# A change to a kernel

A Trainium2 kernel in raw Bass. Each change is traced through the code before it is run; then its result is given, and at the end why.

## The inputs

From the reference program:

~~~python
D_MODEL = 1024
BATCH = 1
SEQ = 128
DEPTH = 2
DEC_BATCH = 1
DEC_SEQ = 1024
PAST_LEN = 128
GRID_W = 64
N_MIXERS = 2
EXPAND = 2
D_INNER = EXPAND * D_MODEL
N_HEADS = 8
HEAD_DIM = D_INNER // (2 * N_HEADS)
V_DIM = 2 * HEAD_DIM
AXIS_DIM = HEAD_DIM // 2
ROPE_BASE = 10000.0
N_FOURIER_GROUPS = 8
FOURIER_GROUP_DIM = D_INNER // N_FOURIER_GROUPS
N_FOURIER_LAYERS = (DEPTH + 1) // 2
N_ATTN_LAYERS = DEPTH // 2
Q_BLOCK = 128
EPS = 1e-6
LAMBDA_STD = 0.1
kernel_name = 'hybrid_fnet_diffattn_dit_step'
_drawn_inputs = setup_inputs
def setup_inputs(seed: int = 0) -> dict:
    key = jax.random.key(seed)
    ks = jax.random.split(key, 19)
    nrm = jax.random.normal
    f32 = jnp.float32
    return {
        'x_prompt': nrm(ks[0], (BATCH, SEQ, D_MODEL), f32),
        'x_sample': nrm(ks[1], (DEC_BATCH, DEC_SEQ, D_MODEL), f32),
        'cache_k': nrm(ks[2], (DEC_BATCH, N_ATTN_LAYERS, PAST_LEN, N_HEADS, 2 * HEAD_DIM), f32),
        'cache_v': nrm(ks[3], (DEC_BATCH, N_ATTN_LAYERS, PAST_LEN, N_HEADS, V_DIM), f32),
        'c': nrm(ks[4], (DEC_BATCH, D_MODEL), f32),
        'c_ctx': nrm(ks[5], (D_MODEL,), f32),
        'norm_g': 1.0 + 0.01 * nrm(ks[6], (DEPTH, D_MODEL), f32),
        'w_ada': 0.5 * D_MODEL ** -0.5 * nrm(ks[7], (DEPTH, D_MODEL, 3 * D_MODEL), f32),
        'b_ada': 0.01 * nrm(ks[8], (DEPTH, 3 * D_MODEL), f32),
        'w_in_fourier': D_MODEL ** -0.5 * nrm(ks[9], (N_FOURIER_LAYERS, D_MODEL, 2 * D_INNER), f32),
        'w_out_fourier': D_INNER ** -0.5 * nrm(ks[10], (N_FOURIER_LAYERS, D_INNER, D_MODEL), f32),
        'w_in_attn': D_MODEL ** -0.5 * nrm(ks[11], (N_ATTN_LAYERS, D_MODEL, 4 * D_INNER), f32),
        'w_out_attn': D_INNER ** -0.5 * nrm(ks[12], (N_ATTN_LAYERS, D_INNER, D_MODEL), f32),
        'lam_q1': LAMBDA_STD * nrm(ks[13], (N_ATTN_LAYERS, HEAD_DIM), f32),
        'lam_k1': LAMBDA_STD * nrm(ks[14], (N_ATTN_LAYERS, HEAD_DIM), f32),
        'lam_q2': LAMBDA_STD * nrm(ks[15], (N_ATTN_LAYERS, HEAD_DIM), f32),
        'lam_k2': LAMBDA_STD * nrm(ks[16], (N_ATTN_LAYERS, HEAD_DIM), f32),
        'subln_g': 1.0 + 0.01 * nrm(ks[17], (N_ATTN_LAYERS, V_DIM), f32),
        'final_norm_g': 1.0 + 0.01 * nrm(ks[18], (D_MODEL,), f32),
    }
def setup_inputs(seed=0):
    import zlib
    import numpy as np
    out = dict(_drawn_inputs(seed))
    spreads = {}
    factors = {'cache_k': 7.531,
     'cache_v': 6.55,
     'norm_g': 5.907,
     'b_ada': 4.032,
     'lam_q1': 64.0,
     'lam_k1': 64.0,
     'lam_q2': 7.231,
     'lam_k2': 7.907,
     'subln_g': 63.831,
     'final_norm_g': 32.638}
    for name, (base, spread) in spreads.items():
        noise = np.random.default_rng([zlib.crc32(name.encode()), seed]).standard_normal(out[name].shape)
        drawn = base * np.exp(spread * noise) if base else spread * noise
        out[name] = __import__('jax').numpy.asarray(drawn.astype(out[name].dtype))
    for name, factor in factors.items():
        out[name] = (out[name] * factor).astype(out[name].dtype)
    return out
~~~

## The kernel

This version passes the check below. Parts that the changes do not touch are left out, as marked.

~~~python
import math
from contextlib import ExitStack
import numpy as np
import concourse.bass as bass
from concourse import mybir
F32 = mybir.dt.float32
F32R = mybir.dt.float32r
ALU = mybir.AluOpType
ACT = mybir.ActivationFunctionType
AX = mybir.AxisListType
P = 128
D = 1024
DT = D // P
NS = 1024
NP = 128
T = NS + NP
CH = 384
NCH = T // CH
TT = T // P
H = 8
E = 2048
ET = E // P
UC = 256
# ... lines 24 to 26 left out
QUAD = 4 * P
HIGH = 168448
SLOTS = 578
# ... lines 30 to 35 left out
BANK = 512
def split3(ap):
    return ap.rearrange("p (a b) -> p a b", a=NCH)
def passes(w_hi, w_lo, x_hi, x_lo):
    return ((w_hi, x_hi), (w_hi, x_lo), (w_lo, x_hi))
# ... lines 41 to 44 left out
    def close_stage(self, nc):
        for semaphore in self.semaphores:
            nc.gpsimd.sem_clear(semaphore)
        for semaphore in self.cleared:
            nc.release_semaphore(semaphore)
        self.semaphores, self.cleared = [], self.semaphores
class InverseRms:
    def __init__(self, sh, sem, ps, name, first, stop, sum_bank, banks):
        self.sh, self.ps, self.first, self.stop, self.sum_bank, self.banks = sh, ps, first, stop, sum_bank, banks
        self.summed, self.rooted, self.inverted, self.spread, self.done = (
            sem(f"{name}_rms_{n}") for n in ("summed", "rooted", "inverted", "spread", "done"))
# ... lines 56 to 82 left out
    def __init__(self, nc, sh, q_d, k_d, past_k, v_d, past_v, g_d, y_d):
        self.q_d, self.k_d, self.past_k, self.g_d, self.y_d = q_d, k_d, past_k, g_d, y_d
        self.v_d, self.past_v = v_d, past_v
        self.q, self.k, at = [], [], sh.base
        for s in range(2):
            for what, size, into in (("q", NS, self.q), ("k", KEYS, self.k)):
                pair = []
                for part in ("hi", "lo"):
                    pair.append(nc.alloc_sbuf_tensor_at(f"a_{what}{s}_{part}", [P, 2, size], F32R, offset=at))
                    at += 4 * 2 * size
                into.append(pair)
        self.end = at
        self.arrived = [[nc.alloc_semaphore(f"a_qk_in{s}{half}") for half in range(2)] for s in range(2)]
        self.v = [[nc.alloc_sbuf_tensor_at(f"a_v{s}_{part}", [P, TT, UC], F32R, offset=sh.base + at + 4 * TT * UC * p)
                   for p, part in enumerate(("hi", "lo"))] for s, at in enumerate((125952, 88064))]
        self.v_arrived = [nc.alloc_semaphore(f"a_v_in{s}") for s in range(2)]
    def load(self, eng, n, s, half):
        arrived = self.arrived[s][half]
        for part in range(2):
            q, k = self.q[s][part][:, half, :].bitcast(F32), self.k[s][part][:, half, :].bitcast(F32)
            eng.dma_start(q, self.q_d[part][n, half][:, 0:NS]).then_inc(arrived, 16)
            eng.dma_start(k[:, 0:NS], self.k_d[part][n, half][:, 0:NS]).then_inc(arrived, 16)
            eng.dma_start(k[:, NS:KEYS], self.past_k[part][n, half]).then_inc(arrived, 16)
# ... lines 106 to 110 left out
class ProjectTiles:
    def __init__(self, nc, sh, w_src):
        def tile(name, shape, offset, dt=F32R):
            return nc.alloc_sbuf_tensor_at(f"p1_{name}", shape, dt, offset=sh.base + offset)
        self.w_src = w_src
        self.x = tile("x", [P, DT, 2 * CH], 49152, F32)
        self.x_late = tile("x_late", [P, DT, CH], 155648, F32)
        self.late_lo = tile("late_lo", [P, DT, CH], 155648)
        self.late_hi = tile("late_hi", [P, DT, CH], 167936)
        at = {(0, 1): (73728, 79872), (0, 0): (86016, 104448), (1, 0): (92160, 110592), (1, 1): (98304, 116736)}
        self.quarter = {key: tuple(tile(f"h{key[0]}{key[1]}_{part}", [P, DT // 2, CH], offset)
                                   for part, offset in zip(("hi", "lo"), offsets)) for key, offsets in at.items()}
        self.w_raw = tile("w_raw", [P, 2, DT * UC], 122880, F32)
        self.w = [[tile(f"w{s}_{part}", [P, DT, UC], offset + 8192 * k) for k, part in enumerate(("hi", "lo"))]
                  for s, offset in enumerate((139264, 49152))]
        self.x_in = [nc.alloc_semaphore(f"p1_x_in{c}") for c in range(NCH)]
        self.t_done, self.h_hi_done, self.h_lo_done = (nc.alloc_semaphore(f"p1_{n}") for n in ("t_done", "h_hi_done", "h_lo_done"))
        self.t_summed = nc.alloc_semaphore("p1_t_summed")
        self.raw_in = [nc.alloc_semaphore(f"p1_raw_in{s}") for s in range(2)]
        self.w_hi_done, self.w_lo_done = (nc.alloc_semaphore(f"p1_{n}") for n in ("w_hi_done", "w_lo_done"))
# ... lines 131 to 142 left out
    def load_w(self, eng, n):
        eng.dma_start(self.w_raw[:, n % 2, :], self.w_src[n]).then_inc(self.raw_in[n % 2], 16)
# ... lines 145 to 155 left out
class OutTiles:
    NR = 4
    AHEAD_D, LATE_D = (slice(0, 5), slice(7, 8)), slice(5, 7)
    def __init__(self, nc, sh, layer):
        def tile(name, shape, offset):
            return nc.alloc_sbuf_tensor_at(f"o{layer}_{name}", shape, F32, offset=sh.base + offset)
        self.y_raw = tile("y_raw", [P, self.NR, CH], 180224)
        self.w_raw = tile("w_raw", [P, 2, D], 186368)
        early = tile("x_early", [P, 6, CH], 194560)
        late = tile("x_late", [P, 2, CH], 186368)
        self.x = [early[:, d, :] for d in range(6)] + [late[:, d, :] for d in range(2)]
        self.sq = tile("sq", [P, CH], 203776)
        self.y_in = [nc.alloc_semaphore(f"o{layer}_y_in{s}") for s in range(self.NR)]
        self.w_in = [nc.alloc_semaphore(f"o{layer}_w_in{s}") for s in range(2)]
        self.x_out = [nc.alloc_semaphore(f"o{layer}_x_out{d}") for d in range(DT)]
    def begin(self, nc, sh, layer):
# ... lines 172 to 176 left out
        self.w_hi_done, self.w_lo_done, self.y_hi_done, self.y_lo_done = (
            nc.alloc_semaphore(f"o{layer}_{n}") for n in ("w_hi_done", "w_lo_done", "y_hi_done", "y_lo_done"))
# ... lines 179 to 182 left out
    def w_hi(self, act, e, ds=slice(0, DT)):
        act.wait_ge(self.w_in[e % 2], 16 * (e // 2 + 1))
        act.copy(self.w[:, ds, 0, e, :], self.raw(e, ds)).then_inc(self.w_hi_done, 1)
    def w_lo(self, dve, e, ds=slice(0, DT)):
# ... lines 187 to 198 left out
    def first_y_hi(self, act, e):
        act.wait_ge(self.y_in[e % self.NR], 16)
        act.copy(self.y_hi[:, e, :], self.y_raw[:, e % self.NR, :]).then_inc(self.y_hi_done, 1)
# ... lines 202 to 205 left out
    def load_y(self, eng, y_src, k, c, e):
        eng.dma_start(self.y_raw[:, k % self.NR, :], y_src[e][:, c * CH:(c + 1) * CH]).then_inc(self.y_in[k % self.NR], 16)
    def load_w(self, eng, w_src, e):
        eng.dma_start(self.w_raw[:, e % 2, :], w_src[e]).then_inc(self.w_in[e % 2], 16)
    def load(self, eng, y_src, w_src):
        for e in range(self.NR):
            self.load_y(eng, y_src, e, 0, e)
            if e < 2:
# ... lines 214 to 222 stand in the diff
        d, odd = k % DT, k // DT
        return self.x[:, d, SLOTS * odd:SLOTS * (odd + 1)]
    def load_w(self, eng, w_u, j, q, d):
        eng.dma_start(self.w_raw[:, j % 3].rearrange("p a b -> p (a b)"), w_u[q, d]).then_inc(self.raw_in[j % 3], 16)
def modulated_gate(nc, sh, fold, x_in, cond, w_ada, b_ada, norm_g, lam_in, subln, final_g, ident, w_src, g_d, w_u):
    with ExitStack() as ctx:
        def at(name, shape, offset, dt=F32):
            return nc.alloc_sbuf_tensor_at(f"g_{name}", shape, dt, offset=sh.base + offset)
        def sem(name):
            return sh.own(nc.alloc_semaphore(f"g_{name}"))
# ... lines 233 to 236 left out
        rows = at("rows", [4, 2 * D], 74752)
        cond4 = at("cond4", [P, DT, 4], 148704, F32R)
        h_hi = at("h_hi", [P, DT, T + 2], 0, F32R)
        wada = at("wada", [P, 3, D], 36928)
        h_lo = at("h_lo", [P, DT, T + 2], 53408, F32R)
        w_raw = at("w_raw", [P, 2, DT * UC], 90336)
        w_hi = at("w_hi", [P, 2, DT, UC], 106720, F32R)
        w_lo = at("w_lo", [P, 2, DT, UC], 123104, F32R)
        stage = at("stage", [P, 2, T], 139488)
        sums = at("sums", [P, 8 * DT], 148704)
        cnd = at("cond", [P, DT, 2], 148960)
        lam4, lam2, elam = at("lam4", [P, 4], 149024), at("lam2", [P, 2], 149056), at("elam", [P, 2], 149088)
        x = fold.x
        first = at("first", [P, 2, 514], 49280)
        rest = at("rest", [P, 2, SLOTS - 512], 149120)
# ... lines 252 to 258 stand in the diff
        x_tile_in = [sem(f"x_in{k}") for k in range(DT)]
        silu_done = sem("silu_done")
# ... lines 261 to 266 stand in the diff
        scaled = [sem(f"scaled{s}") for s in range(2)]
        mod_turned = sem("mod_turned")
        mod_biased = sem("mod_biased")
# ... lines 270 to 274 left out
        rms_summed, rms_rooted, rms_inverted, rms_spread, rms_done = (
            sem(f"rms_{n}") for n in ("summed", "rooted", "inverted", "spread", "done"))
# ... lines 277 to 281 left out
        raw_in = [sem(f"raw_in{s}") for s in range(2)]
        hi_ready = [sem(f"hi_ready{s}") for s in range(2)]
        lo_ready = [sem(f"lo_ready{s}") for s in range(2)]
        proj_done = sem("proj_done")
# ... lines 286 to 290 left out
        summed = sem("summed")
        biased = sem("biased")
        modulated = sem("modulated")
# ... lines 294 to 301 left out
        SUM_UNITS = (3, 6)
        PER = DT
        GROUPS = len(SUM_UNITS) * PER
# ... lines 305 to 314 left out
        def _(sp):
# ... lines 316 to 320 left out
            for k in range(1, DT):
                sp.dma_start(wada0[:, k, :], w_ada[0, k][:, 0:2 * D]).then_inc(wada0_in[k], 16)
            sp.dma_start(w_raw[:, 0, :], w_src[0]).then_inc(raw_in[0], 16)
            for k in range(DT):
                sp.dma_start(x[:, k, 0:T], x_in[k]).then_inc(x_tile_in[k], 16)
            sp.dma_start(w_raw[:, 1, :], w_src[1]).then_inc(raw_in[1], 16)
            def load_wada(r):
                p, row, half = wada_part(r)
                layer, third = (1, half) if p == 0 else (1 - half, 2)
                sp.dma_start(wada[:, r % 3, :], w_ada[layer, row][:, third * D:(third + 1) * D]).then_inc(wada_in[r % 3], 16)
# ... lines 331 to 333 left out
            for n in range(H):
                if n + 2 < H:
                    sp.wait_ge(lo_ready[n % 2], n // 2 + 1)
                    sp.dma_start(w_raw[:, n % 2, :], w_src[n + 2]).then_inc(raw_in[n % 2], 16)
                for b, ranges in enumerate((ROWS0, ROWS1)):
                    for r in ranges[n]:
# ... lines 340 to 348 stand in the diff
        @block.tensor
        def _(pe):
            pe.wait_ge(ones_set, 2)
            pe.wait_ge(cond_split, 1)
            for k in range(DT):
                for q in range(NQ):
                    if q % 2 == 0:
                        pe.wait_ge(row_hi, 2 * k + q // 2 + 1)
                    pe.matmul(ps[0:4, q, :], cond4[:, k, :], wada0_hi[k % 2][:, q * BANK:(q + 1) * BANK],
                              start=(k == 0), stop=False, skip_group_check=True)
                for q in range(NQ):
                    if q % 2 == 0:
                        pe.wait_ge(row_lo, 2 * k + q // 2 + 1)
# ... lines 362 to 373 left out
            def square_sums():
                pe.wait_ge(ss_step, DT)
                for t in range(TT):
                    mm = pe.matmul(ps[:, SUMS, t:t + 1], sh.ss[:, t * P:(t + 1) * P], sh.ones[:, 0:1],
                                   start=(t == 0), stop=True, skip_group_check=True)
                mm.then_inc(rms_summed, 1)
# ... lines 380 to 405 left out
            def first_products(b, d):
                pe.wait_ge(*((first_lo, 1) if d < 4 else (lo_ready[0], 1)))
                pe.wait_ge(h_lo_done, d + 1)
                for j, (a, xv) in enumerate(operands(0, b, d)):
                    for c in range(NCH):
                        mm = product(0, b, d, j, c, a, xv)
                if d == DT - 1:
                    mm.then_inc(proj_done, 1)
# ... lines 414 to 426 stand in the diff
                s = n % 2
                pe.wait_ge(lo_ready[s], n // 2 + 1)
                for b in range(2):
                    pe.wait_ge(scaled[b], n)
                    for d in range(DT):
                        for j, (a, xv) in enumerate(operands(s, b, d)):
                            for c in range(NCH):
                                mm = product(n, b, d, j, c, a, xv)
                        if d == DT - 1:
# ... lines 436 to 441 stand in the diff
            act.activation(sh.cond[:], cnd[:], ACT.Silu).then_inc(silu_done, 1)
            def square(k):
# ... lines 444 to 448 left out
            act.copy(cond4[:, :, 0:2], sh.cond[:, :, :]).then_inc(cond_hi_done, 1)
            for k in range(DT):
# ... lines 451 to 453 left out
                for half in range(2):
                    cols = slice(half * D, (half + 1) * D)
                    act.copy(wada0_hi[k % 2][:, cols], wada0[:, k, cols]).then_inc(row_hi, 1)
# ... lines 457 to 459 left out
            def split_hi(n):
                act.wait_ge(raw_in[n % 2], 16 * (n // 2) + 16)
# ... lines 462 to 470 left out
            for d in range(DT):
# ... lines 472 to 475 left out
                if d == 0:
                    act.copy(h_hi[:, :, T:T + 2], sh.mod[:, 0, 0:DT, :]).then_inc(shift_split, 1)
# ... lines 478 to 481 left out
            act.activation(sh.rms[:, :], ps[:, SUMS, 0:TT], ACT.Sqrt, bias=sh.eps[:, 0:1],
                           scale=1.0 / D).then_inc(rms_rooted, 1)
            for c in range(NCH):
                act.wait_ge(rms_spread, c + 1)
                act.copy(sh.ss[:, c * CH:(c + 1) * CH], ps[:, SPREAD[c], 0:CH]).then_inc(rms_done, 1)
            for n in range(H):
                if 1 <= n < H - 1:
                    split_hi(n + 1)
                for d in NORMS[n - 1] if n > 0 else ():
                    act.wait_ge(t_done, d + 1)
                    for tok, m in PIECES:
# ... lines 493 to 498 stand in the diff
                    op.then_inc(drained[b], 1)
        @block.vector
        def _(dve):
            dve.wait_ge(small_in, 16 * 6)
            dve.tensor_tensor(lam2[:, :], lam4[:, 0:4:2], lam4[:, 1:4:2], ALU.mult).then_inc(lam_prod, 1)
            dve.tensor_scalar(sh.subln[:, :], sh.subln[:, :], 1.0 - LAM_INIT, None, ALU.mult).then_inc(subln_done, 1)
            def add_square(k):
# ... lines 506 to 508 left out
                else:
                    dve.wait_ge(ss_step, k)
                    dve.tensor_tensor(sh.ss[:, :], sh.ss[:, :], sq[:, k % 2, :], ALU.add).then_inc(ss_step, 1)
# ... lines 512 to 517 left out
            dve.tensor_tensor(cond4[:, :, 2:4], sh.cond[:, :, :], cond4[:, :, 0:2].bitcast(F32), ALU.subtract).then_inc(cond_split, 1)
# ... lines 519 to 558 left out
            def scale(n, b):
# ... lines 560 to 592 left out
            def settle():
                dve.wait_ge(fold_step, steps[0])
            def fold_tile(d):
# ... lines 596 to 606 left out
                settle()
                step(dve.tensor_copy(first[:, 1, 256:257], first[:, 1, 128:129]))
                step(dve.tensor_copy(rest[:, 0, 0:1], first[:, 0, 128:129]))
                settle()
                for odd, (sign, other) in enumerate(signs):
                    two = fold.rows(DT * odd + d)
                    up = first[:, odd, :].rearrange("p (a b) -> p a b", b=257)[:, :, 0:P]
                    down = first[:, odd, 1:513].rearrange("p (a b) -> p a b", b=256)[:, :, 255:127:-1]
# ... lines 615 to 620 stand in the diff
                weigh(r)
            dve.wait_ge(rms_rooted, 1)
            dve.reciprocal(sh.rms[:, :], sh.rms[:, :]).then_inc(rms_inverted, 1)
            dve.wait_ge(lam_exp, 1)
            dve.scalar_tensor_tensor(sh.neg_lam[:, :], elam[:, 1:2], -LAM_INIT, elam[:, 0:1],
                                     ALU.add, ALU.subtract).then_inc(lam_done, 1)
# ... lines 627 to 633 left out
            for n in range(1, H):
                if n in SUM_UNITS:
                    for k in range(PER):
                        add_up(PER * SUM_UNITS.index(n) + k)
# ... lines 638 to 640 left out
                    for d in NORMS[n]:
                        norm(d)
                for r in ROWS0[n]:
# ... lines 644 to 667 stand in the diff
            pool.memset(sh.eps[:, :], EPS).then_inc(ones_set, 1)
def project(nc, sh, tiles, x_src, x_stored, rope, out, kept_d, past, ahead, heads):
    LAYER = 1
# ... lines 671 to 674 left out
    def made(n, event):
        return 1 + int(event == "late1") if n == 0 else 2 + len(EVENTS) * (n - 1) + EVENTS.index(event) + 1
# ... lines 677 to 680 left out
    def summed(n, event):
# ... lines 682 to 688 left out
    with ExitStack() as ctx:
        def at(name, shape, offset, dt=F32):
            return nc.alloc_sbuf_tensor_at(f"p1_{name}", shape, dt, offset=sh.base + offset)
        def sem(name):
            return sh.own(nc.alloc_semaphore(f"p1_{name}"))
# ... lines 694 to 719 left out
        ps = ctx.enter_context(nc.psum_tensor("p1_ps", [P, 8, BANK], F32))
# ... lines 721 to 733 left out
        raw_in = [sh.own(semaphore) for semaphore in tiles.raw_in]
        w_hi_done, w_lo_done = sh.own(tiles.w_hi_done), sh.own(tiles.w_lo_done)
# ... lines 736 to 740 left out
        proj_done = sem("proj_done")
# ... lines 742 to 748 left out
        lit, scaled = sem("lit"), sem("scaled")
# ... lines 750 to 756 left out
            sem(f"own_{n}") for n in ("hi", "lo", "multiplied", "squared", "logged", "rooted", "factor", "scaled",
                                      "back", "gated"))
# ... lines 759 to 1222 left out
                    dve.tensor_scalar(x, x, out["scale"][:, b:b + 1], None, ALU.mult).then_inc(scaled, 1)
# ... lines 1224 to 1321 left out
def fourier_mix(nc, sh, fold, w_u, w_ny, g_d, y_d, dft_tok, dft_chan, ahead):
    with ExitStack() as ctx:
# ... lines 1324 to 1328 left out
        def own(name, shape, dt=F32):
            offset = (free[0] + 31) // 32 * 32
            free[0] = offset + size(shape)
            return at(name, shape, dt, offset), offset
        def sem(name):
            return sh.own(nc.alloc_semaphore(f"f_{name}"))
        TILE5 = 5
        REST = SLOTS - 4 * P
        hp_hi, hp_at = own("hp_hi", [P, DT, SLOTS], F32R)
        hp_lo, _ = own("hp_lo", [P, DT, SLOTS], F32R)
        free[0] += size([P, 3, 2, QUAD])
        w_raw = fold.w_raw
        w_sum, _ = own("w_sum", [P, 2, QUAD])
        w_hi, _ = own("w_hi", [P, 3, QUAD], F32R)
        w_lo, _ = own("w_lo", [P, 3, QUAD], F32R)
        free[0] += 8768
        hm_hi, hm_at = own("hm_hi", [P, DT, SLOTS], F32R)
        hm_lo, _ = own("hm_lo", [P, DT, SLOTS], F32R)
        u_hi, u_lo, u_at = [], [], []
        for q in range(2):
            for name, into in (("u_hi", u_hi), ("u_lo", u_lo)):
                tile, offset = own(f"{name}{q}", [P, 2, TILE5, QUAD], F32R)
# ... lines 1351 to 1359 left out
        def aliased(name, shape, dt=F32):
            offset = (late[0] + 31) // 32 * 32
# ... lines 1362 to 1372 left out
        an_hi = aliased("an_hi", [P, SPEC], F32R)
        an_lo = aliased("an_lo", [P, SPEC], F32R)
# ... lines 1375 to 1381 stand in the diff
        zeroed = sem("zeroed")
        gate_step = sem("gate_step")
        fold_hi = sem("fold_hi")
        fold_lo = sem("fold_lo")
        w_summed = sem("w_summed")
        w_hi_done = sem("w_hi_done")
        w_lo_done = sem("w_lo_done")
        chunk_done = sem("chunk_done")
# ... lines 1390 to 1407 left out
        sh.heads_stored = [(semaphore, 16 * H // 2) for semaphore in y_out]
        for semaphore in fold.stored:
            sh.own(semaphore)
        BLOCKS = [(0, 0), (0, 1), (1, 1), (1, 0)]
        CHUNKS = len(BLOCKS) * DT
# ... lines 1413 to 1415 left out
        def token_tile(t):
            return slice(t * P, min((t + 1) * P, SLOTS))
        def rows(t):
            return P if t < 4 else REST
# ... lines 1420 to 1422 left out
        for name, width in (("e0", EVEN), ("e1", EVEN), ("e4", 324), ("e2", 256), ("e3", 256),
                            ("o0", EVEN), ("o1", EVEN), ("o4", 66), ("o2", 256), ("o3", 256)):
# ... lines 1425 to 1436 stand in the diff
        count = 0
        for n in UNITS:
# ... lines 1439 to 1442 left out
        def spectrum_at(part):
            return (slice(0, 324), slice(324, SPEC))[part]
        def width(what, part):
            return 324 if part == 0 else 256
        @block.sync
# ... lines 1448 to 1457 stand in the diff
                    sp.dma_start(tok_raw[:, :], dft_tok).then_inc(tok_in, 16)
                    sp.dma_start(chan_raw[:, :], dft_chan).then_inc(chan_in, 16)
# ... lines 1460 to 1464 left out
            for semaphore in fold.stored:
# ... lines 1466 to 1472 left out
            for n in range(H):
# ... lines 1474 to 1481 left out
                sp.dma_start(y_d[n], y[:, s]).then_inc(y_out[s], 16)
                if n + 3 < H:
# ... lines 1484 to 1504 stand in the diff
                    mm.then_inc(chunk_done, 1)
            pe.wait_ge(ny_split, 2)
            pe.wait_ge(bank_lo, BANKS - 8 + 3)
            for d in range(DT):
                for p, (a, x) in enumerate(passes(ny_hi[:, d, :], ny_lo[:, d, :], hp_hi[:, d, :], hp_lo[:, d, :])):
# ... lines 1510 to 1520 left out
            def tokens(n):
                q, at_col = n // 4, (n % 4) * P
                for k, (what, part) in enumerate(pieces(n)):
# ... lines 1524 to 1528 left out
                    for m, name in enumerate(order):
                        t = int(name[1])
                        if n == H:
                            hi, lo = (x[0:rows(t), t, :] for x in (un_hi, un_lo))
                        else:
                            hi, lo = (x[q][0:rows(t), what == "B", t, at_col:at_col + P] for x in (u_hi, u_lo))
# ... lines 1535 to 1540 left out
            def spectra(n):
# ... lines 1542 to 1551 left out
                for near in range(2):
                    bank = 3 + 2 * s + near
                    for m in range(2):
                        for p, (a, tile) in enumerate(passes(chan_hi[:, near + 2 * m, :], chan_lo[:, near + 2 * m, :], ab_hi, ab_lo)):
                            for half, x in enumerate(moving(tile, m, near)):
                                pe.matmul(ps[:, bank, 256 * half:256 * half + 256], a, x,
                                          start=(m == 0 and p == 0 and half == 0), stop=(m == 1 and p == 2),
                                          skip_group_check=True)
# ... lines 1560 to 1577 left out
        def _(pool):
            pool.memset(un_hi[:].bitcast(F32), 0.0).then_inc(zeroed, 1)
            pool.memset(un_lo[:].bitcast(F32), 0.0).then_inc(zeroed, 1)
# ... lines 1581 to 1588 stand in the diff
                h_hi = (hp_hi, hm_hi)[k // DT]
                act.copy(h_hi[:, k % DT, :], fold.rows(k)).then_inc(fold_hi, 1)
            def drain(bank):
                b, t = bank // TILE5, bank % TILE5
# ... lines 1593 to 1602 stand in the diff
                rows_hi(DT + d)
                weights_hi(DT + d + 1)
                if d == 0:
                    for semaphore in fold.stored:
# ... lines 1607 to 1609 left out
            for j in range(2 * DT, CHUNKS):
                if j + 1 < CHUNKS:
# ... lines 1612 to 1616 left out
            act.copy(tok_hi[:, :], tok_raw[:, :]).then_inc(const_hi, 1)
            act.wait_ge(chan_in, 16)
            act.copy(chan_hi[:].rearrange("p a b -> p (a b)"), chan_raw[:, :]).then_inc(const_hi, 1)
# ... lines 1620 to 1630 left out
            def spectrum_hi(n):
                for k, (what, part) in enumerate(pieces(n)):
# ... lines 1633 to 1640 left out
                    act.copy(into, ps[0:held, piece % 3, 0:wide]).then_inc(spec_hi, 1)
# ... lines 1642 to 1646 left out
        def _(dve):
            done = [0]
            def step(op):
                done[0] += 1
                op.then_inc(gate_step, 1)
            def settle():
# ... lines 1653 to 1670 stand in the diff
                b, t = bank // TILE5, bank % TILE5
                q, odd = BLOCKS[b]
# ... lines 1673 to 1682 stand in the diff
                              ny_hi[:].rearrange("p d g -> p (d g)").bitcast(F32), ALU.subtract).then_inc(ny_split, 1)
            for d in range(DT):
                weights_sum(DT + d + 1)
                weights_lo(DT + d)
                rows_lo(DT + d)
# ... lines 1688 to 1690 left out
            for j in range(2 * DT, CHUNKS):
# ... lines 1692 to 1710 left out
            def spectrum_lo(n, k):
# ... lines 1712 to 1715 left out
                if n == H:
                    into, hi, held = an_lo[0:H, span], an_hi[0:H, span], H
                else:
                    held = P - (what == "B")
                    into, hi = (x[0:held, n % 2, int(what == "B"), span] for x in (ab_lo, ab_hi))
# ... lines 1721 to 1768 left out
def out_project(nc, sh, layer, y_src, w_src, x_src, x_dst, tiles, stored, y_out=None, following=None):
    with ExitStack() as ctx:
        def at(name, shape, offset, dt=F32):
            return nc.alloc_sbuf_tensor_at(f"o{layer}_{name}", shape, dt, offset=sh.base + offset)
        def sem(name):
            return sh.own(nc.alloc_semaphore(f"o{layer}_{name}"))
# ... lines 1775 to 1777 left out
        AHEAD = (0, 2)[layer]
# ... lines 1779 to 1783 left out
        w_raw, y_raw, x, sq, NR = tiles.w_raw, tiles.y_raw, tiles.x, tiles.sq, tiles.NR
        ps = ctx.enter_context(nc.psum_tensor(f"o{layer}_ps", [P, 8, BANK], F32))
# ... lines 1786 to 1792 left out
        w_hi_done, w_lo_done, y_hi_done, y_lo_done = (
            sh.own(semaphore) for semaphore in (tiles.w_hi_done, tiles.w_lo_done, tiles.y_hi_done, tiles.y_lo_done))
# ... lines 1795 to 1800 left out
        early_rms = InverseRms(sh, sem, ps, "early", 0, 2 * NCH, 6, (5, 7))
# ... lines 1802 to 2072 left out
def attention(nc, sh, keys_in, g_d, y_d, ahead, following):
    with ExitStack() as ctx:
        def sb(name, shape, dt=F32):
            return ctx.enter_context(nc.sbuf_tensor(f"a_{name}", shape, dt))
        def sem(name):
            return sh.own(nc.alloc_semaphore(f"a_{name}"))
        q, k, v = keys_in.q, keys_in.k, keys_in.v
        def at(name, shape, offset, dt=F32):
# ... lines 2081 to 2089 left out
        ps = ctx.enter_context(nc.psum_tensor("a_ps", [P, 8, BANK], F32))
# ... lines 2091 to 2116 left out
        GROUPS = [(0, 1, 2, 3), (4, 5, 6, 7), (8,)]
# ... lines 2118 to 2384 left out
def build(nc, a):
    with ExitStack() as ctx:
        sh = Shared()
        sh.semaphores, sh.cleared = [], []
        def sb(name, shape):
            return ctx.enter_context(nc.sbuf_tensor(name, shape, F32))
        sh.ones = sb("ones", [P, P])
        sh.cond = sb("cond_silu", [P, DT, 2])
        sh.bias = sb("ada_bias", [P, 2, 3 * DT, 2])
        sh.norm_g = sb("norm_g_cols", [P, 2, DT, 2])
        sh.ident = sb("ident", [P, P])
        sh.rms = sb("rms", [P, TT])
        sh.eps = sb("eps", [P, 1])
        sh.mod = sb("mod", [P, 2, 3 * DT, 2])
        sh.ss = sb("ss", [P, T])
        sh.neg_lam = sb("neg_lam", [P, 1])
        sh.subln = sb("subln_col", [P, 2])
        sh.final_g = sb("final_g_col", [P, DT])
# ... lines 2403 to 2415 stand in the diff
        sh.close_stage(nc)
        halves = "n c b r t -> n c (b r) t"
        by_part = lambda what, view, **sizes: [a[f"{what}_{part}"].rearrange(view, **sizes) for part in ("hi", "lo")]
# ... lines 2419 to 2421 left out
        def first_head(eng):
            for half in range(2):
                keys_in.load(eng, 0, 0, half)
# ... lines 2425 to 2448 left out
def tables():
# ... lines 2450 to 2461 left out
    even, odd = 2 * np.arange(NS // 4 + 1), 2 * np.arange(NS // 4) + 1
# ... lines 2463 to 2511 left out
    mirror, rows = mirror_order(), rows_of_half()
# ... lines 2513 to 2554 left out
~~~

## The check

Each version is built for the chip and then run in the instruction-level simulator with its race detector on. The run must end, and the outputs must be finite and agree with the reference within bounds. A version can fail by a data race, a semaphore race, a deadlock, NaN or inf, wrong values, a read of memory that it has not written, or a refusal by the build. The simulator fills memory that was never written with NaN and refuses most reads of bytes that still belong to an earlier tile.

## Change 1, to the kernel above

~~~diff
--- before.py
+++ after.py
@@ -214,9 +214,14 @@
                 self.load_w(eng, w_src, e)
 XW = 1156
 class FoldTiles:
-    def __init__(self, nc, sh):
+    def __init__(self, nc, sh, ps):
+        self.ps = ps
         self.x = nc.alloc_sbuf_tensor_at("f_x", [P, DT, XW], F32, offset=sh.base + 152384)
         self.w_raw = nc.alloc_sbuf_tensor_at("f_w_raw", [P, 3, 2, QUAD], F32, offset=sh.base + 36992)
+        early = lambda name, width, offset, dt: nc.alloc_sbuf_tensor_at(f"f_early_{name}", [P, 2, width], dt, offset=sh.base + offset)
+        self.early_sum = early("sum", QUAD, 90432, F32)
+        self.early_hi, self.early_lo = early("hi", QUAD, 94528, F32R), early("lo", QUAD, 98624, F32R)
+        self.early_row_hi, self.early_row_lo = early("row_hi", SLOTS, 102720, F32R), early("row_lo", SLOTS, 107360, F32R)
         self.stored = [nc.alloc_semaphore(f"p0_stored{s}") for s in range(2)]
         self.raw_in = [nc.alloc_semaphore(f"f_raw_in{s}") for s in range(3)]
     def rows(self, k):
@@ -252,7 +257,7 @@
         lift = at("lift", [P, 2, 2], 149664)
         weighed = at("weighed", [P, 2, 2 * D], 189376)
         NQ = 2 * D // BANK
-        ps = ctx.enter_context(nc.psum_tensor("g_ps", [P, 8, BANK], F32))
+        ps = fold.ps
         TURNED, LAM, SUMS, SPREAD = 4, 5, 3, (7, 3, 7)
         cond_in, small_in = sem("cond_in"), sem("small_in")
         wada0_in = [sem(f"wada0_in{k}") for k in range(DT)]
@@ -261,6 +266,7 @@
         cond_hi_done, cond_split = sem("cond_hi_done"), sem("cond_split")
         row_hi, row_lo, row_used = sem("row_hi"), sem("row_lo"), sem("row_used")
         first_lo = sem("first_lo")
+        early_summed, early_hi_done, early_lo_done = sem("early_summed"), sem("early_hi_done"), sem("early_lo_done")
         mod_mm = sem("mod_mm")
         row_out = [sem(f"row_out{k}") for k in range(2)]
         shift_split = sem("shift_split")
@@ -340,9 +346,13 @@
                         if r + 3 < 4 * DT:
                             sp.wait_ge(weighed_done, r + 1)
                             load_wada(r + 3)
-                    if n == H - 1 and b == 1:
+                    if n == H - 1 and b == 0:
                         sp.wait_ge(weighed_done, 4 * DT)
                         for j in range(3):
+                            fold.load_w(sp, w_u, j, 0, j)
+                    if n == H - 1 and b == 1:
+                        sp.wait_ge(early_summed, 2)
+                        for j in range(3, 5):
                             fold.load_w(sp, w_u, j, 0, j)
                     sp.wait_ge(drained[b], n + 1)
                     sp.dma_start(g_d[2 * n + b], stage[:, b, :]).then_inc(stored[b], 16)
@@ -414,13 +424,12 @@
             for d in range(DT - 2):
                 for b in range(2):
                     first_products(b, d)
-                if d == 4:
-                    square_sums()
+            square_sums()
+            first_products(0, DT - 2)
             spread(0)
             spread(1)
-            first_products(0, DT - 2)
+            first_products(0, DT - 1)
             spread(2)
-            first_products(0, DT - 1)
             first_products(1, DT - 2)
             first_products(1, DT - 1)
             for n in range(1, H):
@@ -436,6 +445,17 @@
                             mm.then_inc(proj_done, 1)
                         if n in SUM_UNITS and b == 0:
                             turn_sums(PER * SUM_UNITS.index(n) + d)
+            pe.wait_ge(early_lo_done, 2)
+            pe.wait_ge(scaled[0], H)
+            pe.wait_ge(summed, GROUPS)
+            for t in range(5):
+                if t == 4:
+                    pe.wait_ge(scaled[1], H)
+                slots = slice(t * P, min((t + 1) * P, SLOTS))
+                for p, (a, xv) in enumerate(passes(fold.early_row_hi[:, 0, slots], fold.early_row_lo[:, 0, slots],
+                                                   fold.early_hi[:, 0, :], fold.early_lo[:, 0, :])):
+                    pe.matmul(ps[0:slots.stop - slots.start, t, :], a, xv, start=(p == 0), stop=False,
+                              skip_group_check=True)
         @block.scalar
         def _(act):
             act.wait_ge(cond_in, 16)
@@ -493,6 +513,12 @@
                         op = act.activation(x[:, d, tok], x[:, d, tok], ACT.Identity, bias=sh.mod[:, 0, d, m:m + 1])
                     op.then_inc(shifted, 1)
                 for b in range(2):
+                    if n == H - 1 and b == 1:
+                        act.wait_ge(proj_done, 2 * (H - 1))
+                        for j in range(2):
+                            act.wait_ge(early_summed, j + 1)
+                            act.copy(fold.early_hi[:, j, :], fold.early_sum[:, j, :]).then_inc(early_hi_done, 1)
+                            act.copy(fold.early_row_hi[:, j, :], fold.rows(j)).then_inc(early_hi_done, 1)
                     act.wait_ge(scaled[b], n + 1)
                     for tok, m in PIECES:
                         op = act.activation(stage[:, b, tok], stage[:, b, tok], ACT.Silu, bias=lift[:, b, m:m + 1])
@@ -615,6 +641,26 @@
                     step(dve.tensor_tensor(two[:, 0:256].rearrange("p (a b) -> p a b", b=P), up, down, sign))
                     step(dve.tensor_tensor(two[:, 256:512].rearrange("p (a b) -> p a b", b=P), up, down, other))
                     step(dve.tensor_copy(two[:, 512:578], rest[:, odd, :]))
+            def modulate():
+                dve.wait_ge(summed, GROUPS)
+                by_tile = sums[:, :].rearrange("p (j c) -> p j c", c=2)
+                dve.tensor_tensor(sh.mod[:, 1], by_tile[:, 0:3 * DT], sh.bias[:, 1], ALU.add).then_inc(biased, 1)
+                dve.tensor_tensor(sh.mod[:, 0, 2 * DT:3 * DT], by_tile[:, 3 * DT:4 * DT],
+                                  sh.bias[:, 0, 2 * DT:3 * DT], ALU.add).then_inc(modulated, 1)
+                dve.wait_ge(biased, 1)
+                scale = sh.mod[:, 1, DT:2 * DT]
+                dve.scalar_tensor_tensor(scale, scale, 1.0, sh.norm_g[:, 1], ALU.add, ALU.mult).then_inc(modulated, 1)
+            def early_sum(j):
+                dve.wait_ge(fold.raw_in[j], 16)
+                dve.wait_ge(proj_done, 2 * (H - 1))
+                dve.tensor_tensor(fold.early_sum[:, j, :], fold.w_raw[:, j, 0, :], fold.w_raw[:, j, 1, :],
+                                  ALU.add).then_inc(early_summed, 1)
+            def early_low(j):
+                dve.wait_ge(early_hi_done, 2 * j + 2)
+                settle()
+                dve.tensor_tensor(fold.early_lo[:, j, :], fold.early_sum[:, j, :], fold.early_hi[:, j, :].bitcast(F32), ALU.subtract)
+                dve.tensor_tensor(fold.early_row_lo[:, j, :], fold.rows(j), fold.early_row_hi[:, j, :].bitcast(F32),
+                                  ALU.subtract).then_inc(early_lo_done, 1)
             split_lo(1)
             dve.wait_ge(ss_step, DT)
             for r in ROWS0[0][:2]:
@@ -644,24 +690,24 @@
                     weigh(r)
                 if n == 1:
                     split_lo(2)
+                if n == H - 1:
+                    modulate()
                 for d in FOLDS0[n]:
                     fold_tile(d)
                 scale(n, 0)
+                if n == H - 1:
+                    for j in range(2):
+                        early_sum(j)
                 if 1 < n < H - 1:
                     split_lo(n + 1)
                 for r in ROWS1[n]:
                     weigh(r)
                 for d in FOLDS1[n]:
                     fold_tile(d)
+                    if d == 6:
+                        for j in range(2):
+                            early_low(j)
                 scale(n, 1)
-            dve.wait_ge(summed, GROUPS)
-            by_tile = sums[:, :].rearrange("p (j c) -> p j c", c=2)
-            dve.tensor_tensor(sh.mod[:, 1], by_tile[:, 0:3 * DT], sh.bias[:, 1], ALU.add).then_inc(biased, 1)
-            dve.tensor_tensor(sh.mod[:, 0, 2 * DT:3 * DT], by_tile[:, 3 * DT:4 * DT],
-                              sh.bias[:, 0, 2 * DT:3 * DT], ALU.add).then_inc(modulated, 1)
-            dve.wait_ge(biased, 1)
-            scale = sh.mod[:, 1, DT:2 * DT]
-            dve.scalar_tensor_tensor(scale, scale, 1.0, sh.norm_g[:, 1], ALU.add, ALU.mult).then_inc(modulated, 1)
         @block.gpsimd
         def _(pool):
             pool.memset(sh.ones[:, :], 1.0).then_inc(ones_set, 1)
@@ -1375,7 +1421,7 @@
         late[0] = sh.base + 30720
         y = aliased("y", [P, 2, 2, T])
         g = aliased("g", [P, 3, 2, T])
-        ps = ctx.enter_context(nc.psum_tensor("f_ps", [P, 8, BANK], F32))
+        ps = fold.ps
         raw_in = [sh.own(semaphore) for semaphore in fold.raw_in]
         ny_in = sem("ny_in")
         tok_in, chan_in = sem("tok_in"), sem("chan_in")
@@ -1425,12 +1471,13 @@
             cols[name] = slice(start, start + width)
             start += width
         block = ctx.enter_context(nc.Block())
+        ROWS = [*range(2, DT), 0, 1, *range(DT, 2 * DT)]
         def wait_chunk(eng, j):
             b, d = j // DT, j % DT
             if d == DT - 1:
                 eng.wait_ge(bank_done, TILE5 * (b + 1))
             else:
-                eng.wait_ge(chunk_done, (DT - 1) * b + d + 1)
+                eng.wait_ge(chunk_done, (DT - 1) * b + d)
         PIECES = [("A", 0), ("A", 1), ("B", 0), ("B", 1)]
         UNITS = [0, H] + list(range(1, H))
         first_piece = {}
@@ -1448,10 +1495,10 @@
         def _(sp):
             def load_w(j):
                 q = BLOCKS[j // DT][0]
-                sp.wait_ge(w_summed, j - 2)
+                sp.wait_ge(w_summed, j - 4)
                 fold.load_w(sp, w_u, j, q, j % DT)
             sp.dma_start(ny_raw[:, :], w_ny).then_inc(ny_in, 16)
-            for j in range(3, CHUNKS):
+            for j in range(5, CHUNKS):
                 load_w(j)
                 if j == 3 * DT + 2:
                     sp.wait_ge(bank_done, TILE5 * 3)
@@ -1484,21 +1531,25 @@
                     sp.dma_start(g[:, n % 3], g_d[n + 3]).then_inc(g_in[n % 3], 16)
         @block.tensor
         def _(pe):
-            for j in range(CHUNKS):
+            for j in range(1, CHUNKS):
                 b, d = j // DT, j % DT
                 q, odd = BLOCKS[b]
-                h_hi, h_lo = ((hp_hi, hp_lo), (hm_hi, hm_lo))[odd]
-                pe.wait_ge(w_lo_done, j + 1)
-                if b < 2:
-                    pe.wait_ge(fold_lo, j + 1)
+                h_hi, h_lo = (x[:, d, :] for x in ((hp_hi, hp_lo), (hm_hi, hm_lo))[odd])
+                if j == 1:
+                    h_hi, h_lo = fold.early_row_hi[:, 1, :], fold.early_row_lo[:, 1, :]
+                    u_w = fold.early_hi[:, 1, :], fold.early_lo[:, 1, :]
+                else:
+                    pe.wait_ge(w_lo_done, j - 1)
+                    u_w = w_hi[:, j % 3, :], w_lo[:, j % 3, :]
+                    if b < 2:
+                        pe.wait_ge(fold_lo, j - 1 if b == 0 else j + 1)
                 for t in range(TILE5):
                     bank = TILE5 * b + t
                     if d == 0 and bank >= 8:
                         pe.wait_ge(bank_lo, bank - 8 + 1)
-                    for p, (a, x) in enumerate(passes(h_hi[:, d, token_tile(t)], h_lo[:, d, token_tile(t)],
-                                                      w_hi[:, j % 3, :], w_lo[:, j % 3, :])):
+                    for p, (a, x) in enumerate(passes(h_hi[:, token_tile(t)], h_lo[:, token_tile(t)], *u_w)):
                         mm = pe.matmul(ps[0:rows(t), bank % 8, :], a, x, start=(d == 0 and p == 0),
-                                       stop=(d == DT - 1 and p == 2))
+                                       stop=(d == DT - 1 and p == 2), skip_group_check=(b == 0))
                     if d == DT - 1:
                         mm.then_inc(bank_done, 1)
                 if d < DT - 1:
@@ -1581,8 +1632,8 @@
         @block.scalar
         def _(act):
             def weights_hi(j):
-                act.wait_ge(w_summed, j + 1)
-                if j >= 3:
+                act.wait_ge(w_summed, j - 1)
+                if j >= 5:
                     wait_chunk(act, j - 3)
                 act.copy(w_hi[:, j % 3, :], w_sum[:, j % 2, :]).then_inc(w_hi_done, 1)
             def rows_hi(k):
@@ -1593,10 +1644,12 @@
                 q, odd = BLOCKS[b]
                 act.wait_ge(bank_done, bank + 1)
                 act.copy(u_hi[q][0:rows(t), odd, t, :], ps[0:rows(t), bank % 8, :]).then_inc(bank_hi, 1)
-            weights_hi(0)
-            for d in range(DT):
+            weights_hi(2)
+            for d in range(2, DT):
                 rows_hi(d)
                 weights_hi(d + 1)
+            for d in range(2):
+                rows_hi(d)
             act.wait_ge(ny_in, 16)
             act.copy(ny_hi[:].rearrange("p d g -> p (d g)"), ny_raw[:, :]).then_inc(ny_split, 1)
             for d in range(DT):
@@ -1653,18 +1706,18 @@
                 dve.wait_ge(gate_step, done[0])
             def weights_sum(j):
                 dve.wait_ge(raw_in[j % 3], 16 * (j // 3) + 16)
-                if j >= 2:
-                    dve.wait_ge(w_lo_done, j - 1)
+                if j >= 4:
+                    dve.wait_ge(w_lo_done, j - 3)
                 odd = BLOCKS[j // DT][1]
                 dve.tensor_tensor(w_sum[:, j % 2, :], w_raw[:, j % 3, 0, :], w_raw[:, j % 3, 1, :],
                                   ALU.subtract if odd else ALU.add).then_inc(w_summed, 1)
             def weights_lo(j):
-                dve.wait_ge(w_hi_done, j + 1)
+                dve.wait_ge(w_hi_done, j - 1)
                 dve.tensor_tensor(w_lo[:, j % 3, :], w_sum[:, j % 2, :], w_hi[:, j % 3, :].bitcast(F32),
                                   ALU.subtract).then_inc(w_lo_done, 1)
             def rows_lo(k):
                 h_hi, h_lo = ((hp_hi, hp_lo), (hm_hi, hm_lo))[k // DT]
-                dve.wait_ge(fold_hi, k + 1)
+                dve.wait_ge(fold_hi, ROWS.index(k) + 1)
                 dve.tensor_tensor(h_lo[:, k % DT, :], fold.rows(k), h_hi[:, k % DT, :].bitcast(F32),
                                   ALU.subtract).then_inc(fold_lo, 1)
             def drain(bank):
@@ -1673,10 +1726,12 @@
                 dve.wait_ge(bank_hi, bank + 1)
                 dve.tensor_tensor(u_lo[q][0:rows(t), odd, t, :], ps[0:rows(t), bank % 8, :],
                                   u_hi[q][0:rows(t), odd, t, :].bitcast(F32), ALU.subtract).then_inc(bank_lo, 1)
-            weights_sum(0)
-            for d in range(DT):
+            weights_sum(2)
+            for d in range(2, DT):
                 weights_sum(d + 1)
                 weights_lo(d)
+                rows_lo(d)
+            for d in range(2):
                 rows_lo(d)
             dve.wait_ge(ny_split, 1)
             dve.tensor_tensor(ny_lo[:].rearrange("p d g -> p (d g)"), ny_raw[:, :],
@@ -2403,13 +2458,14 @@
         sh.base = (nc.sbuf_base + 31) // 32 * 32
         def tiles(x):
             return x.rearrange("(n b) p t -> n p b t", b=2)
-        fold = FoldTiles(nc, sh)
-        modulated_gate(nc, sh, fold, a["xT"], a["cond"], a["w_ada"], a["b_ada"], a["norm_g"], a["lam"], a["subln"], a["final_g"],
-                       a["ident"], a["w_in0"], a["g0"], a["w_u"])
-        sh.close_stage(nc)
         mixed_y = OutTiles(nc, sh, 0)
-        fourier_mix(nc, sh, fold, a["w_u"], a["w_ny"], tiles(a["g0"]), tiles(a["y0"]), a["dft_tok"], a["dft_chan"],
-                    lambda eng: mixed_y.load(eng, a["y0"], a["w_out0"]))
+        with nc.psum_tensor("gf_ps", [P, 8, BANK], F32) as gate_fourier_ps:
+            fold = FoldTiles(nc, sh, gate_fourier_ps)
+            modulated_gate(nc, sh, fold, a["xT"], a["cond"], a["w_ada"], a["b_ada"], a["norm_g"], a["lam"], a["subln"], a["final_g"],
+                           a["ident"], a["w_in0"], a["g0"], a["w_u"])
+            sh.close_stage(nc)
+            fourier_mix(nc, sh, fold, a["w_u"], a["w_ny"], tiles(a["g0"]), tiles(a["y0"]), a["dft_tok"], a["dft_chan"],
+                        lambda eng: mixed_y.load(eng, a["y0"], a["w_out0"]))
         sh.close_stage(nc)
         projected = ProjectTiles(nc, sh, a["w_in1"])
         out_project(nc, sh, 0, a["y0"], a["w_out0"], a["xT"], a["x1"], mixed_y, sh.heads_stored, following=projected)
~~~

### Trace

1. The hunks, in order.
- `FoldTiles` takes `ps` and gains five SBUF tiles at offsets 90432 to 107360.
- `modulated_gate` uses `fold.ps`; new semaphores `early_summed`, `early_hi_done`, `early_lo_done`.
- SP: loads j = 0..2 move to b == 0 of n = 7; loads j = 3, 4 follow at b == 1.
- PE: `square_sums`, `spread` and `first_products` reordered; 15 new matmuls into banks 0..4.
- ACT: four copies into `early_hi` and `early_row_hi` at n = 7, b = 1.
- DVE: `modulate` moved into n = 7; `early_sum` and `early_low` added.
- `fourier_mix`: shared `ps`, `ROWS`, counts shifted, chunk 0 dropped, chunk 1 fed from the early tiles.
- `build`: one PSUM tensor spans both stages; `OutTiles` is made earlier.

2. Where the new tiles lie, as offsets from `sh.base`. `early_sum` is 2·512·4 = 4096 bytes: 90432 to 94528. `early_hi` ends at 98624 and `early_lo` at 102720. `early_row_hi` is 2·578·4 = 4624 bytes: 102720 to 107344. `early_row_lo` covers 107360 to 111984. They do not overlap each other. In the gate stage, `w_raw` is 90336 to 106720, with slot 0 up to 98528 and slot 1 after it. `w_hi` slot 0 is 106720 to 114912. `h_lo` ends at 53408 + 8·1154·4 = 90336, below all of them.

3. Does `early_sum` overwrite `w_raw` slot 0 too soon? The last load into slot 0 is `w_src[6]`. Its readers are `split_hi(6)` and `split_lo(6)`, and PE waits `lo_ready[0]` before the products of unit 6. `proj_done` rises twice per unit, so 14 means units 0..6 are finished. `dve.wait_ge(proj_done, 2 * (H - 1))` stands before the write, which orders it.

4. ACT's copies. `early_hi` spans both raw slots, and `early_row_hi` reaches 624 bytes into `w_hi` slot 0. Slot 0 of `w_hi` is last read by unit 6, and `act.wait_ge(proj_done, 2 * (H - 1))` covers that. Slot 1 of `w_raw` is last read by `split_lo(7)`, issued at n = 6 on DVE. `early_sum(j)` comes later on DVE, after `scale(7, 0)`, and ACT waits `early_summed`. PE began unit 7 only after `lo_ready[1]` reached 4, and ACT has waited `scaled[0] >= 8` by then. That chain covers slot 1.

5. The read of `fold.rows(j)` on ACT, j = 0, 1. The writer is `fold_tile(d)` on DVE. ACT waits on `early_summed`, not on `fold_step`. The read is ordered if tiles 0 and 1 are folded before `early_sum` in DVE's program. `FOLDS0` and `FOLDS1` are left out. If d = 0 or 1 were folded in `FOLDS1[7]`, ACT would read unfolded rows. The printed lines place only d = 6 after `early_sum`, since `early_low` waits on its result.

6. Deadlock in the tail? DVE at n = 7 runs `scale(7, 0)`, `early_sum(0..1)`, then the folds with `early_low`, then `scale(7, 1)`. `early_sum` needs `raw_in[j] >= 16`. SP issues those loads after `weighed_done >= 32`. If any `weigh(r)` sat in `ROWS1[7]`, DVE would wait on SP and SP on DVE. `ROWS1` is left out, but `modulate` already needs `summed >= 16`, whose sums are turned in units 3 and 6, which points to all rows being weighed earlier. ACT makes its copies before `act.wait_ge(scaled[1], 8)`, so `early_low` can finish before `scale(7, 1)`. PE's `early_lo_done >= 2` wait follows the unit 7 products. No cycle appears, provided d = 6 is in some `FOLDS1` list at n = 7.

7. Loads into `fold.w_raw`, 36992 to 49280, over `wada` (36928 to 49216): `weighed_done >= 4 * DT` guards them at the new place. The last 64 bytes lie past `wada` and before `first` at 49280. `h_hi` ends at 8·1154·4 = 36928, so unit 7's operands stay clear. Loads j = 3, 4 reuse slots 0, 1 after `sp.wait_ge(early_summed, 2)`. Could `raw_in[0] >= 16` be met by load 3 rather than load 0? Load 3 is issued only after the wait's instruction has completed, so it cannot. In `fourier_mix`, `weights_sum(2)` waits `raw_in[2] >= 16`, and j = 3, 4 wait for 32, matching the loads. These semaphores are owned only in `fourier_mix`, so the first `close_stage` leaves them. SP's section ends without a wait for loads 3 and 4; their counts are waited in the next stage.

8. `early_low(j)`. `early_hi_done >= 2j + 2` covers both ACT copies. The first subtraction has no increment of its own. The Trainium skill, "DVE: scalar operands, raw-bit mode, write accounting and state across instructions", calls the DVE queue one in-order queue, and "VectorE: DVE Perf Modes" warns that this does not fence a read of the previous op's output. Here the reader is PE, waiting on later ops. For `early_lo[:, 0]` three later DVE ops precede the count of 2. `early_lo[:, 1]` is read only in the next stage. The read of `early_sum` on DVE is ordered through ACT's wait.

9. The early matmuls into banks 0..4. Banks 0..3 are entered after `scaled[0] >= 8`, bank 4 after `scaled[1] >= 8`. That fits b = 0 in banks 0..2 and b = 1 from bank 4; `product` is left out. Bank 3 is `SUMS` and `SPREAD[1]`, drained by `rms_done` long before; `summed >= 16` covers `turn_sums`. Shapes: t = 4 gives slots 512..578, 66 output partitions, 512 columns, one bank. `start=(p == 0)` opens each bank once. Both operands are F32R, written under their own names.

10. Accumulation across stages. Chunk 1 adds with `start` false. The Trainium skill, "PSUM — Partial Sum Buffer", says a matmul without `first_mm` adds where the bits are set, and only TensorE changes them. No other matmul touches banks 0..4 between. `skip_group_check=(b == 0)` covers the split group. `rows(4)` = 66 agrees.

11. Counts in `fourier_mix`. `w_summed` after `weights_sum(j)` is j − 1. `load_w(5)` waits 1, that is sum 2, which freed slot 2; j = 31 waits 27, sum 28. `weights_hi(j)` waits j − 1. `weights_sum(4)` waits `w_lo_done >= 1`, that is `weights_lo(2)`, the last reader of `w_sum` slot 0. `chunk_done` after chunk (b, d) is 7b + d: chunk 2 gives 2, chunk 8 gives 7, chunk 28 gives 25, all as `wait_chunk` asks. `fold_lo`: row 2 gives 1, row 7 gives 6, rows 0, 1 give 8, row 8 gives 9 = j + 1. `fold_hi` follows `ROWS` in ACT's order. Block 3 reuses `hp` rows 0, 1, long written. Waits in the left-out parts of the later loops cannot be seen.

12. Do the early tiles survive until chunk 1? Offsets in `fourier_mix`: `hp` 2·18496 = 36992, raw to 49280, `w_sum` to 53376, `w_hi`, `w_lo` to 65664, gap to 74432, `hm_hi` 74432 to 92928, `hm_lo` 92928 to 111424, taking the start as 0, which the 36992 of `fold.w_raw` confirms. `hm_hi` ends below `early_hi` at 94528 and covers only the dead `early_sum`. `hm_lo` covers the four live tiles; chunk 1 reads halves 96576–98624, 100672–102720, 105032–107344, 109672–111984. `rows_lo(8)` writes 92928 to 95240, clear of them. `rows_lo(9)` writes 95240 to 97552, overlapping. Before it DVE ran `weights_lo(9)`, after `weights_hi(9)`, which waited `wait_chunk(act, 6)`, so chunk 1 is complete. `u_hi0` starts at 111424, over the tail of `early_row_lo`, and is written after `bank_done`. The offsets of `ny_*` are left out.

13. PE reorder. `spread(0)`, `spread(1)` now follow `first_products(0, 6)`. `proj_done` still rises for b = 0, then b = 1. `square_sums` waits `ss_step >= 8`, and `spread` is left out; moving both later on PE delays `rms_done`, while `h_lo_done` for d = 6 must not depend on it. `first_products(0, 7)` now precedes `spread(2)`; the ACT loop over d stands before the `rms_spread` waits, so no cycle is printed.

14. Weighing. Every printed count agrees, and no printed line gives a fault. The riskiest new access is chunk 1's read of the early tiles under `hm_lo`, closed by `wait_chunk(act, j - 3)`. Next is ACT's read of `fold.rows(j)`, resting on `early_summed` and unseen fold lists; a race there is possible, not shown. The forecast is that the version passes.

Verdict before the run: it passes the check (chance of passing: 62 in 100).

### Result

The version passed the check. It also gave the right result on a Trainium2 chip.

## Why change 1 passed

A near version read memory that it had not written, or went out of bounds:

~~~text
RuntimeError: Attempt to read data for psum tensor f_ps (id: 2) accessed memory that's potentially conflicting with
  - g_ps (line 259, 
~~~

From that version to this one:

~~~diff
--- before.py
+++ after.py
@@ -215,5 +215,6 @@
 XW = 1156
 class FoldTiles:
-    def __init__(self, nc, sh):
+    def __init__(self, nc, sh, ps):
+        self.ps = ps
         self.x = nc.alloc_sbuf_tensor_at("f_x", [P, DT, XW], F32, offset=sh.base + 152384)
         self.w_raw = nc.alloc_sbuf_tensor_at("f_w_raw", [P, 3, 2, QUAD], F32, offset=sh.base + 36992)
@@ -257,5 +258,5 @@
         weighed = at("weighed", [P, 2, 2 * D], 189376)
         NQ = 2 * D // BANK
-        ps = ctx.enter_context(nc.psum_tensor("g_ps", [P, 8, BANK], F32))
+        ps = fold.ps
         TURNED, LAM, SUMS, SPREAD = 4, 5, 3, (7, 3, 7)
         cond_in, small_in = sem("cond_in"), sem("small_in")
@@ -1421,5 +1422,5 @@
         y = aliased("y", [P, 2, 2, T])
         g = aliased("g", [P, 3, 2, T])
-        ps = ctx.enter_context(nc.psum_tensor("f_ps", [P, 8, BANK], F32))
+        ps = fold.ps
         raw_in = [sh.own(semaphore) for semaphore in fold.raw_in]
         ny_in = sem("ny_in")
@@ -2458,11 +2459,12 @@
         def tiles(x):
             return x.rearrange("(n b) p t -> n p b t", b=2)
-        fold = FoldTiles(nc, sh)
-        modulated_gate(nc, sh, fold, a["xT"], a["cond"], a["w_ada"], a["b_ada"], a["norm_g"], a["lam"], a["subln"], a["final_g"],
-                       a["ident"], a["w_in0"], a["g0"], a["w_u"])
-        sh.close_stage(nc)
         mixed_y = OutTiles(nc, sh, 0)
-        fourier_mix(nc, sh, fold, a["w_u"], a["w_ny"], tiles(a["g0"]), tiles(a["y0"]), a["dft_tok"], a["dft_chan"],
-                    lambda eng: mixed_y.load(eng, a["y0"], a["w_out0"]))
+        with nc.psum_tensor("gf_ps", [P, 8, BANK], F32) as gate_fourier_ps:
+            fold = FoldTiles(nc, sh, gate_fourier_ps)
+            modulated_gate(nc, sh, fold, a["xT"], a["cond"], a["w_ada"], a["b_ada"], a["norm_g"], a["lam"], a["subln"], a["final_g"],
+                           a["ident"], a["w_in0"], a["g0"], a["w_u"])
+            sh.close_stage(nc)
+            fourier_mix(nc, sh, fold, a["w_u"], a["w_ny"], tiles(a["g0"]), tiles(a["y0"]), a["dft_tok"], a["dft_chan"],
+                        lambda eng: mixed_y.load(eng, a["y0"], a["w_out0"]))
         sh.close_stage(nc)
         projected = ProjectTiles(nc, sh, a["w_in1"])
~~~

The most fragile place is the accumulation that now spans two stages. In `modulated_gate`, 15 matmuls open banks 0..4 with `start=(p == 0), stop=False`. `fourier_mix` runs `for j in range(1, CHUNKS)`, so `start=(d == 0 and p == 0)` is never true in block 0, and chunk 1 adds onto what chunk 0 left.

The deciding rule comes from the message: the simulator refuses most reads of bytes that still belong to an earlier tensor. The near version kept two tensors over all 8 banks. Chunk 0 wrote as `g_ps`, and the read through `f_ps` was refused as conflicting with `g_ps`. The message names no instruction; the reader is likely chunk 1's first accumulating matmul. The kernel before the change had the same two names, but there chunk 0 opened each bank under `f_ps` itself.

`with nc.psum_tensor("gf_ps", [P, 8, BANK], F32)` around both stages, with `ps = fold.ps` in each, gives writer and reader one name.

The Trainium skill, "PSUM — Partial Sum Buffer", says the written-bits belong to physical PSUM and tensors aliasing a bank share them. The refusal is therefore likely the checker's alone; the near version on a chip: not run.

The trace in hindsight. Steps 10 to 12 carried the forecast: the written-bits, the shifted counts, and `wait_chunk(act, j - 3)` guarding the early tiles under `hm_lo`. Step 10 argued from the bits alone. It never tied chunk 1's accumulation to the shared tensor, which step 1 only listed, and step 14 left that access out of its ranking. Steps 5 and 6 rested on the left-out `FOLDS0`, `FOLDS1` and `ROWS1`; step 9 guessed the banks of `product`; step 13 rested on the left-out `spread`; steps 11 and 12 left unseen waits and offsets open. The pass settles these for this run: no race on `fold.rows(j)` was reported and no deadlock arose.

To carry over. When a matmul accumulation is opened in one stage and continued without `start` in the next, check that both stages address the same PSUM tensor, allocated around both, and that no matmul with `start` enters those banks in between.
